# A change to a kernel

A Trainium2 kernel in raw Bass. Each change is traced through the code before it is run; then its result is given, and at the end why.

## The inputs

From the reference program:

~~~python
D_MODEL = 1024
BATCH = 1
SEQ = 256
DEPTH = 1
D_MIX = D_MODEL
D_CONV = D_MIX // 2
D_RET = D_MIX - D_CONV
N_RET_HEADS = 4
RET_HEAD_DIM = D_RET // N_RET_HEADS
CONV_WIDTH = 31
CHUNK = 128
D_FF = ((8 * D_MODEL // 3 + 255) // 256) * 256
D_PLE = 256
ROPE_BASE = 10000.0
EPS = 1e-6
D_IN = 2 * D_CONV + 4 * D_RET
DEPTH_2 = 2
GRID_W = 64
CTX_LEN = 256
N_MIXERS = 2
HEAD_DIM = 64
DA_HEADS = D_MODEL // (2 * HEAD_DIM)
NA_HEADS = D_MODEL // HEAD_DIM
NA_WIN_ROWS = 8
NA_WIN_COLS = 16
D_FF_2 = ((8 * D_MODEL + 3 * 256 - 1) // (3 * 256)) * 256
ROPE_THETA = 10000.0
Q_BLOCK = 128
_drawn_inputs = setup_inputs
def setup_inputs(seed=0):
    out = dict(first_inputs(seed))
    for name, value in second_inputs(seed + 1).items():
        if name != "x":
            out[name + "_2"] = value
    return out
def setup_inputs(seed=0):
    import zlib
    import numpy as np
    out = dict(_drawn_inputs(seed))
    spreads = {}
    factors = {'mix_pre_norm': 4.377,
     'conv_dw_b': 4.599,
     'conv_ln_w': 8.0,
     'conv_ln_b': 8.0,
     'mix_post_norm': 7.416,
     'ffn_pre_norm': 7.502,
     'ffn_post_norm': 8.0,
     'ple_post_norm': 8.0,
     'ada_b_2': 4.408,
     'norm_mix_2': 8.0,
     'norm_ffn_2': 5.067,
     'da_lambda_q1_2': 7.526,
     'da_lambda_k1_2': 8.0,
     'da_subln_2': 8.0,
     'na_rpb_2': 200.0,
     'norm_final_2': 23.274}
    for name, (base, spread) in spreads.items():
        noise = np.random.default_rng([zlib.crc32(name.encode()), seed]).standard_normal(out[name].shape)
        drawn = base * np.exp(spread * noise) if base else spread * noise
        out[name] = __import__('jax').numpy.asarray(drawn.astype(out[name].dtype))
    for name, factor in factors.items():
        out[name] = (out[name] * factor).astype(out[name].dtype)
    return out
~~~

## The kernel

This version passes the check below. Parts that the changes do not touch are left out, as marked.

~~~python
from contextlib import ExitStack
import numpy as np
import concourse.bass as bass
from concourse import mybir
F32 = mybir.dt.float32
F32R = mybir.dt.float32r
BF16 = mybir.dt.bfloat16
ALU = mybir.AluOpType
ACT = mybir.ActivationFunctionType
AX_X = mybir.AxisListType.X
P = 128
D = 1024
KT = D // P
SEQ = 256
NT = 2 * SEQ
FF = 2816
FT = FF // P
EPS = 1e-6
HALF = 4
SLOTS = 4
CONV_W = 31
CONV_T = 4
RET_H = 4
DA_H = 8
NA_H = 16
LAM_INIT = 0.2
NEG = -1.0e37
PHASES = [("in_u", 4), ("in_f", 6), ("in_v", 2), ("out", 4), ("gu", 22), ("dn", 12), ("pp", 1), ("pg", 4)]
for _l in range(2):
    PHASES += [(f"q{_l}", 4), (f"k{_l}", 4), (f"v{_l}", 4), (f"wo{_l}", 4), (f"gu{_l}", 22), (f"dn{_l}", 12)]
class Phase:
    def __init__(self, name, step0, steps, pair0):
        self.name, self.step0, self.steps, self.pair0 = name, step0, steps, pair0
        self.per_pair = 3 if name.startswith("dn") else 1
        self.body = 1 if name == "pp" else 2 * self.per_pair
        self.iters = steps // self.body
        self.pairs = 4 if name == "pp" else steps // self.per_pair
def plan():
    out, step, pair = {}, 0, 0
    for name, steps in PHASES:
        out[name] = ph = Phase(name, step, steps, pair)
        step += steps
        pair += ph.pairs
    return out, step
PH, STEPS = plan()
UNITS = 2 * STEPS
XL_COUNT = {"m0": 6 * KT, "f0": 8 * KT, "m1": 10 * KT, "f1": 11 * KT}
SUMMED = {"post1": "out", "fpost1": "dn", "ple1": "pg", "f0": "wo0", "m1": "dn0", "f1": "wo1", "final": "dn1"}
NORMS = ["pre1", "post1", "fpre1", "fpost1", "c0", "ple1", "m0", "f0", "m1", "f1", "final"]
PCOLS = [("mix_pre", KT), ("mix_post", KT), ("ffn_pre", KT), ("ffn_post", KT), ("ple_post", KT), ("final", KT),
         ("n_mix", 2 * KT), ("n_ffn", 2 * KT), ("ada_b", 96), ("conv_w", CONV_T * CONV_W), ("conv_b", CONV_T),
         ("ln_w", CONV_T), ("ln_b", CONV_T), ("subln", 1), ("lam", 256)]
PAT = {}
_at = 0
for _n, _w in PCOLS:
    PAT[_n] = (_at, _w)
    _at += _w
NPAR = _at
ADA_UNITS = 6 * D // P
ADA_SLOTS = 4
ADA_WOVEN = {"in_u": (3, 3, 0, 6)}
_at = 6
for _n, _per, _slots in (("out", 1, 2), ("gu", 1, 2), ("dn", 4, 4), ("pg", 2, 4), ("q0", 4, 4), ("k0", 3, 3), ("v0", 3, 3)):
    ADA_WOVEN[_n] = (_per, _slots, _at, _per * PH[_n].pairs)
    _at += _per * PH[_n].pairs
assert _at == 2 * ADA_UNITS and ADA_WOVEN["pg"][2] >= ADA_UNITS
def last_tenant(name, s):
    last = None
    for other, (_, slots, a0, units) in ADA_WOVEN.items():
        if other == name:
            return last
        if s < slots:
            last = max(a for a in range(a0, a0 + units) if (a - a0) % slots == s)
def slot_tenants(name, s):
    n = 0
    for other, (_, slots, _, units) in ADA_WOVEN.items():
        if other == name:
            return n
        n += units // slots if s < slots else 0
def build(nc, wall, wada, cond, xin, pin, par, tab, tab_ret, tab_rope, tab_mask, rpb, out):
    with ExitStack() as ctx:
        sems = {}
        def S(name):
            if name not in sems:
                sems[name] = ctx.enter_context(nc.semaphore(name))
            return sems[name]
        base = nc.sbuf_base
        base = (base + 31) // 32 * 32
        limit = nc.sbuf_usable_end
        arena_bytes = (limit - base) // 32 * 32
        ctx.enter_context(nc.sbuf_tensor("arena", [P, arena_bytes // 4], F32))
        cursor = [base]
        def at(name, shape, offset, dt=F32):
            size = 4 * int(np.prod(shape[1:]))
            assert offset + size <= base + arena_bytes, (name, offset + size - base - arena_bytes)
            return nc.alloc_sbuf_tensor_at(name, shape, dt, offset=offset)
        def sb(name, shape, dt=F32):
            o = cursor[0]
            cursor[0] = (o + 4 * int(np.prod(shape[1:])) + 31) // 32 * 32
            return at(name, shape, o, dt)
        class Region:
            def __init__(self, offset, size):
                self.o, self.end = offset, offset + size
            def take(self, name, shape, dt=F32):
                o = self.o
                self.o = (o + 4 * int(np.prod(shape[1:])) + 31) // 32 * 32
                assert self.o <= self.end, (name, self.o - self.end)
                return at(name, shape, o, dt)
        h = sb("h", [P, KT, NT])
        xs_at = cursor[0]
        xh = sb("xh", [P, KT, NT], F32R)
        xl = sb("xl", [P, KT, NT], F32R)
        y = sb("y", [P, KT, NT])
        y_at = cursor[0] - 4 * KT * NT
        raw = sb("raw", [P, SLOTS, HALF, 256])
        wh = sb("wh", [P, SLOTS, HALF, 256], F32R)
        wl = sb("wl", [P, SLOTS, HALF, 256], F32R)
        rstd = sb("rstd", [P, NT])
        prm = sb("prm", [P, NPAR])
        ones = sb("ones", [P, P])
        ident = sb("ident", [P, P])
        mod = sb("mod", [P, 2, 48, 2])
        gsc = sb("gsc", [P, 2, 2, KT, 2])
        lam4 = sb("lam4", [P, 8])
        eps = sb("eps", [P, 1])
        idle = sb("idle", [P, 1])
        big_at = cursor[0]
        BIG = 4 * FT * NT * 2
        assert big_at + BIG <= base + arena_bytes, big_at + BIG - base - arena_bytes
        sq = at("sq", [P, KT, NT], xs_at)
        fh = {SEQ: at("fh1", [P, FT, SEQ], big_at, F32R), NT: at("fh2", [P, FT, NT], big_at, F32R)}
        fl = {SEQ: at("fl1", [P, FT, SEQ], big_at + 4 * FT * SEQ, F32R),
              NT: at("fl2", [P, FT, NT], big_at + 4 * FT * NT, F32R)}
        sil = at("sil", [P, 2, NT], y_at)
        ft = at("ft", [P, 2, NT], y_at + 8 * NT)
        r = Region(big_at, BIG)
        u = r.take("u", [P, 16, SEQ])
        vb = r.take("vb", [P, 2, 512])
        up = r.take("up", [P, CONV_T, CONV_W - 1 + SEQ])
        cy = r.take("cy", [P, CONV_T, SEQ])
        sw = r.take("sw", [P, 8, SEQ])
        st = r.take("st", [P, RET_H, 384])
        on = r.take("on", [P, 2, RET_H, P])
        dt_ = r.take("dt_", [P, RET_H, 384])
        rcs = r.take("rcs", [P, 2, SEQ])
        ssq = r.take("ssq", [P, 8])
        csb = at("csb", [P, 2, D], big_at + BIG - 4 * D * (ADA_SLOTS + 2))
        ada = at("ada", [P, ADA_SLOTS, D], big_at + BIG - 4 * D * ADA_SLOTS)
        unread = nc.alloc_sbuf_tensor_at("unread", [P, D], BF16, offset=big_at + BIG - 4 * D * (ADA_SLOTS + 2) - 2 * D)
        assert r.o <= big_at + BIG - 4 * D * (ADA_SLOTS + 2) - 2 * D
        mix = at("mix", [P, KT, SEQ], y_at)
        r = Region(big_at, BIG)
        ptf = r.take("ptf", [P, 2, SEQ])
        pth = r.take("pth", [P, 2, SEQ], F32R)
        ptl = r.take("ptl", [P, 2, SEQ], F32R)
        ppo = r.take("ppo", [P, KT, SEQ])
        r = Region(big_at, BIG)
        qk = r.take("qk", [P, 2, KT, NT])
        vv = r.take("vv", [P, 4, D])
        rope = r.take("rope", [P, 2, SEQ])
        qkr = r.take("qkr", [P, 2, 2, NT])
        rtmp = r.take("rtmp", [P, 2, 2, SEQ])
        e2 = r.take("e2", [P, 2, 2, 512])
        pt = r.take("pt", [P, 2, 4, P])
        sm = r.take("sm", [P, 6, 16])
        osq = r.take("osq", [P, 2, P])
        ort = r.take("ort", [P, 4, DA_H])
        sww = at("sww", [P, 2, KT, SEQ], y_at)
        r = Region(big_at, BIG)
        q1 = r.take("q1", [P, KT, SEQ])
        k1 = r.take("k1", [P, KT, NT])
        v1 = r.take("v1", [P, 4, D])
        bias = r.take("bias", [P, 2, NA_H, SEQ])
        e1 = r.take("e1", [P, 2, 512])
        pt1 = r.take("pt1", [P, 2, 4, P])
        sm1 = r.take("sm1", [P, 8, 8])
        qks = r.take("qks", [P, 2, SEQ + NT])
        o1 = at("o1", [P, 2, D], y_at)
        mask = at("mask", [P, SEQ], y_at + 12 * D)
        ps = ctx.enter_context(nc.psum_tensor("ps", [P, 8, 512], F32))
        landed = [S(f"landed{k}") for k in range(SLOTS)]
        hi_ready, lo_ready = S("hi_ready"), S("lo_ready")
        units_done = S("units_done")
        ada_landed = [S(f"ada_landed{k}") for k in range(ADA_SLOTS)]
        ada_used = S("ada_used")
        bank_free = S("bank_free")
        def pair_banks(j, n, wide=False):
            if n == SEQ and wide:
                return ps[:, 2 * j:2 * j + 2, 0:SEQ]
            if n == SEQ:
                return ps[:, j, :].rearrange("p (a b) -> p a b", a=2)
            return ps[:, 2 * j:2 * j + 2, :]
        def tile_bank(j, o, n, wide=False):
            return ps[:, j, o * SEQ:o * SEQ + SEQ] if n == SEQ and not wide else ps[:, 2 * j + o, 0:n]
        csb_ps = (ps[:, 2:4, :], ps[:, 5:7, :])
        conv_ps = ps[:, 6:8, :].rearrange("p a (b c) -> p (a b) c", b=2)
        def par_ap(name, a=0, n=None):
            o, w = PAT[name]
            n = w - a if n is None else n
            return prm[:, o + a:o + a + n]
        def run(eng, ph, body, peel=0):
            if ph.iters - peel > 1:
                with eng.Fori(0, ph.iters - peel) as i:
                    body(i)
            elif ph.iters - peel == 1:
                body(0)
            for i in range(ph.iters - peel, ph.iters):
                body(i)
        def pair_done(eng, ph, i, pair):
            eng.wait_ge(units_done, i * (2 * ph.body) + (2 * ph.step0 + 2 * ph.per_pair * (pair + 1) + SLOTS))
        def steps(eng, iters, per, depth, step):
            for w in range(per):
                step(0, w)
            with eng.Fori(1, iters) as i:
                for w in range(per):
                    step(i, w)
            for w in range(depth):
                step(iters, w)
        def live(i, w, iters, per):
            return not isinstance(i, int) or 0 <= i * per + w < iters * per
        def square_sums(name, n):
            if n == SEQ:
                return sq[:, 0:2, SEQ:NT], sq[:, 2, SEQ:NT]
            home = sq if name == "m1" else y
            return home[:, 0:2, :], home[:, 2, :]
        def settled(eng):
            eng.wait_ge(S("x_in"), 16)
        class Link:
            def __init__(self, eng, name):
                self.eng, self.sem, self.n, self.off = eng, S(name), 0, 0
            def __call__(self, ins):
                self.n += 1
                ins.then_inc(self.sem, 1)
                self.eng.wait_ge(self.sem, self.off + self.n)
            def steps(self, iters, per, depth, links, step):
                def counted(i, w):
                    if not isinstance(i, int):
                        if w == 0:
                            self.n0, self.n = self.n, 0
                        self.off = i * links + (self.n0 - links)
                    step(i, w)
                    if not isinstance(i, int) and w == per - 1:
                        assert self.n == links, (self.n, links)
                        self.n, self.off = self.n0 + links * (iters - 1), 0
                steps(self.eng, iters, per, depth, counted)
        block = ctx.enter_context(nc.Block())
        @block.sync
        def _(sp):
            def load(u_, slot):
                sp.wait_ge(lo_ready, u_ + 1)
                sp.dma_start(raw[:, slot, :, :], wall[u_, :, :, :]).then_inc(landed[slot], 16)
            def load_ada(name, i, s):
                per, slots, a0, _ = ADA_WOVEN[name]
                n = 2 * per
                if s < slots and last_tenant(name, s) is not None:
                    sp.wait_ge(ada_used, last_tenant(name, s) + 1 + ADA_SLOTS)
                sp.wait_ge(ada_used, i * n + (a0 + s + 1 + ADA_SLOTS - slots))
                sp.dma_start(ada[:, s % slots, :], wada[i * n + (a0 + s), :, :]).then_inc(ada_landed[s % slots], 16)
            def stream(u0, u1, name=None):
                n = SLOTS if name is None else 4 * PH[name].per_pair
                a = 0 if name is None else 2 * ADA_WOVEN[name][0]
                if u1 - u0 >= n:
                    with sp.Fori(0, (u1 - u0) // n) as i:
                        for s in range(n):
                            load(i * n + (u0 + s), (u0 + s) % SLOTS)
                            for s_ in range(s * a // n, (s + 1) * a // n):
                                load_ada(name, i, s_)
                for u_ in range(u0 + (u1 - u0) // n * n, u1):
                    load(u_, u_ % SLOTS)
            sp.dma_start(h[:, :, 0:SEQ], xin[:, :, 0:SEQ]).then_inc(S("x_in"), 16)
            sp.dma_start(csb[:], bass.AP(cond.tensor, 0, [[0, P], [D, 2], [1, D]])).then_inc(S("cond_in"), 16)
            for s in range(2):
                load(s, s)
            sp.dma_start(prm[:], par).then_inc(S("prm_in"), 16)
            sp.dma_start(ident[:], tab).then_inc(S("tab_in"), 16)
            sp.dma_start(dt_[:], tab_ret[:, 0:RET_H * 384].rearrange("p (a b) -> p a b", a=RET_H))\
                .then_inc(S("ret_in"), 16)
            sp.dma_start(rcs[:], tab_ret[:, RET_H * 384:].rearrange("p (a b) -> p a b", a=2))\
                .then_inc(S("ret_in"), 16)
            for u_ in range(2, 2 * PH["in_u"].steps):
                load(u_, u_ % SLOTS)
                if u_ >= 2:
                    load_ada("in_u", 0, u_ - 2)
            sp.dma_start(h[:, :, SEQ:NT], xin[:, :, SEQ:NT]).then_inc(S("ctx_in"), 16)
            at_ = 2 * PH["in_u"].steps
            for name in list(ADA_WOVEN)[1:]:
                if at_ < 2 * PH[name].step0:
# ... lines 288 to 291 left out
            for k in range(0, KT, 4):
                sp.wait_ge(S("final_ready"), k + 4)
                sp.dma_start(out[:, k:k + 4, :], y[:, k:k + 4, 0:SEQ]).then_inc(S("stored"), 16)
            sp.wait_ge(S("stored"), 32)
        @block.gpsimd
        def _(pool):
            def low(u_, slot):
                pool.wait_ge(hi_ready, u_ + 1)
                nc.gpsimd.tensor_tensor(wl[:, slot, :, :], raw[:, slot, :, :], wh[:, slot, :, :].bitcast(F32),
                                        ALU.subtract).then_inc(lo_ready, 1)
# ... lines 302 to 304 left out
            def lows(u0, u1):
                with pool.Fori(0, (u1 - u0) // SLOTS) as i:
                    for s in range(SLOTS):
                        low(i * SLOTS + (u0 + s), (u0 + s) % SLOTS)
                for u_ in range(u0 + (u1 - u0) // SLOTS * SLOTS, u1):
                    low(u_, u_ % SLOTS)
# ... lines 311 to 325 left out
            pool.wait_ge(S("swap_in"), 8 * 16)
            pool.wait_ge(bank_free, PH["v0"].pair0 + 2)
            with pool.Fori(0, DA_H // 2) as i:
                for hh in range(2):
# ... lines 330 to 349 left out
        def _(act):
            def high(u_, n, slot):
                act.wait_ge(landed[slot], n * 16)
                act.wait_ge(units_done, u_ + 1)
                nc.scalar.activation(wh[:, slot, :, :], raw[:, slot, :, :], ACT.Copy).then_inc(hi_ready, 1)
            def high_step(ph, i, j):
                for half in range(2):
                    c = 2 * (ph.step0 + j + 1) + half
                    if isinstance(i, int) and c + 2 * ph.body * i >= UNITS:
                        return
                    high(i * (2 * ph.body) + c, i * (2 * ph.body // SLOTS) + (c // SLOTS + 1), c % SLOTS)
            def stream_only(ph, peel=0):
                def body(i):
                    for j in range(ph.body):
                        high_step(ph, i, j)
                run(act, ph, body, peel)
            preloads = [0]
            def preload(func):
                if preloads[0]:
                    act.wait_ge(S("preloaded"), preloads[0])
                nc.scalar.activation(idle[:], eps[:], func).then_inc(S("preloaded"), 1)
                preloads[0] += 1
            def root(name, n, t0=0):
                preload(ACT.Sqrt)
                act.wait_ge(S("sum_ready"), NORMS.index(name) + 1)
                nc.scalar.activation(rstd[:, t0:n], ps[:, 4, t0:n], ACT.Sqrt, scale=1.0 / D, bias=eps[:, 0:1])\
                    .then_inc(S("root_ready"), 1)
            def norm(name, src, n, h_count=None, t0=0):
                for k in range(KT):
                    if h_count is not None:
                        act.wait_ge(S("h_ready"), h_count + k + 1)
                    nc.scalar.activation(sq[:, k, t0:n], src[:, k, t0:n], ACT.Square).then_inc(S("sq_ready"), 1)
                root(name, n, t0)
            def split(sem, count0, src, n, scale=None):
                for k in range(KT):
                    act.wait_ge(S(sem), count0 + k + 1)
                    nc.scalar.activation(xh[:, k, 0:n], src[:, k, 0:n], ACT.Copy,
                                         scale=1.0 if scale is None else scale[:, k:k + 1]).then_inc(S("xh_ready"), 1)
            def split_shifted(count0, l, shift, n):
                for k in range(KT):
                    act.wait_ge(S("xr_ready"), count0 + k + 1)
                    for c in range(n // SEQ):
                        t = slice(c * SEQ, c * SEQ + SEQ)
                        nc.scalar.activation(xh[:, k, t], y[:, k, t], ACT.Identity,
                                             bias=mod[:, l, 8 * shift + k, c:c + 1]).then_inc(S("xh_ready"), 1)
# ... lines 395 to 399 left out
            act.wait_ge(S("cond_in"), 16)
            nc.scalar.activation(csb[:], csb[:], ACT.Silu).then_inc(S("cond_ready"), 1)
            act.wait_ge(S("consts"), 2)
            root("pre1", SEQ)
# ... lines 404 to 406 left out
            def take(ph, i, j, dst, src, func):
                pair_done(act, ph, i, j)
                act.wait_ge(bank_free, i * 2 + (ph.pair0 + j + 2))
                settled(act)
                nc.scalar.activation(dst, src, func).then_inc(bank_free, 1)
# ... lines 412 to 418 left out
            def take_qkg(i):
                gate = isinstance(i, int)
                if gate:
                    act.wait_ge(bank_free, PH["in_f"].pair0 + 4 + 2)
                    for half in range(2):
                        a, b = slice(64 * half, 64 * half + 64), slice(64 - 64 * half, 128 - 64 * half)
                        act.dma_start(sw[a, :, :], u[b, 4:12, :]).then_inc(S("ret_swap"), 16)
                for j in range(2):
                    high_step(PH["in_f"], i, j)
                    take(PH["in_f"], i, j, u[:, bass.ds(i * 4 + (2 * j + 4), 2), :], pair_banks(j, SEQ),
                         ACT.Silu if gate else ACT.Copy)
# ... lines 430 to 449 left out
            for c in range(CONV_T):
                nc.scalar.activation(mix[:, c, :], cy[:, c, :], ACT.Silu, scale=par_ap("ln_w", c, 1),
                                     bias=par_ap("ln_b", c, 1)).then_inc(S("mix_conv"), 1)
                act.wait_ge(S("mix_conv"), c + 1)
                nc.scalar.activation(xh[:, c, 0:SEQ], mix[:, c, :], ACT.Copy).then_inc(S("xh_ready"), 1)
            act.wait_ge(S("mix_ret"), 1)
            for c in range(CONV_T, KT):
                nc.scalar.activation(xh[:, c, 0:SEQ], mix[:, c, :], ACT.Copy).then_inc(S("xh_ready"), 1)
            act.wait_ge(S("cond_ready"), 1)
            act.wait_ge(S("ret_on"), 1)
            act.wait_ge(S("ln_root"), 1)
            for c in range(2):
                nc.scalar.activation(csb_ps[c], csb[:, c, :].rearrange("p (a b) -> p a b", a=2), ACT.Copy)\
                    .then_inc(S("cond_psum"), 1)
            stream_only(PH["out"])
            root("post1", SEQ)
            norm("fpre1", h, SEQ, 0)
            split("xr_ready", KT, y, SEQ, par_ap("ffn_pre"))
            def gate_up(ph, n, f0):
                def body(i):
                    for j in range(2):
                        high_step(ph, i, j)
                        pair_done(act, ph, i, j)
                        act.wait_ge(S("f_lo"), i * 2 + (f0 + j + 1))
                        nc.scalar.activation(sil[:, j, 0:n], tile_bank(j, 0, n), ACT.Silu).then_inc(S("silu_ready"), 1)
                        act.wait_ge(bank_free, i * 2 + (ph.pair0 + j + 3))
                        settled(act)
                        nc.scalar.activation(fh[n][:, i * 2 + j, :], ft[:, j, 0:n], ACT.Copy).then_inc(S("f_hi"), 1)
                preload(ACT.Silu)
                run(act, ph, body)
# ... lines 480 to 486 left out
            act.wait_ge(S("p_in"), 16)
            nc.scalar.activation(pth[:], ptf[:], ACT.Copy).then_inc(S("p_hi"), 1)
            high_step(PH["pp"], 0, 0)
            split("h_ready", KT, h, SEQ)
            def gate_e(i):
                ph = PH["pg"]
                for j in range(2):
                    high_step(ph, i, j)
                    pair_done(act, ph, i, j)
                    act.wait_ge(bank_free, i * 2 + (ph.pair0 + j + 1))
                    nc.scalar.activation(sil[:, j, :].rearrange("p (a b) -> p a b", a=2),
                                         pair_banks(j, SEQ), ACT.Sigmoid).then_inc(S("sigm_ready"), 1)
# ... lines 499 to 502 left out
            for l in range(2):
# ... lines 504 to 509 left out
                if l == 1:
                    act.wait_ge(S("xl_ready"), XL_COUNT["m1"])
                    act.dma_start(mask[:], tab_mask).then_inc(S("mask_in"), 16)
                    for t in range(2):
# ... lines 514 to 520 left out
                if l == 0:
                    act.wait_ge(bank_free, PH["v0"].pair0 + 2)
                    for b in range(4):
                        src, dst = slice(32 * b, 32 * b + 32), slice(32 * (b ^ 1), 32 * (b ^ 1) + 32)
# ... lines 525 to 528 left out
                if l == 0:
                    def exps(v, q, k3, r6):
                        act.wait_ge(S("pt_psum"), v + 1)
                        for m in range(2):
                            act.wait_ge(S("s_max"), v + 1)
                            for t in range(1 if k3 < 2 else 2):
                                c = slice(0, 512) if k3 < 2 else slice(t * 256, t * 256 + 256)
                                nc.scalar.activation(e2[:, q, m, c], ps[:, 2 * q + m, c], ACT.Exp, scale=0.125,
                                                     bias=sm[:, r6, 2 * t + m:2 * t + m + 1],
                                                     accum_out=sm[:, r6, 4 + 2 * t + m:5 + 2 * t + m])\
                                    .then_inc(S("e_ready"), 2 if k3 < 2 else 1)
                    def probs(v, q):
                        act.wait_ge(S("pt_psum"), v + 3)
                        act.wait_ge(S("pv_done"), v + 1)
                        nc.scalar.activation(pt[:, q, :, :], ps[:, 4 + q, :].rearrange("p (a b) -> p a b", a=4), ACT.Copy)\
                            .then_inc(S("pt_ready"), 1)
# ... lines 545 to 557 left out
                    def step(i, w):
                        if live(i, w - 4, DA_H // 2, 6):
                            u_ = w - 4
                            take_o(i * 6 + u_, i * 2 + u_ // 3, u_ % 2, u_ % 3, u_ % 6)
                        if live(i, w - 2, DA_H // 2, 6):
                            probs(i * 6 + (w - 2), w % 2)
                        if live(i, w, DA_H // 2, 6):
                            exps(i * 6 + w, w % 2, w % 3, w)
# ... lines 566 to 568 left out
                    for t in range(4):
                        for b in range(2):
                            act.wait_ge(S("o_t"), 2 * t + b + 1)
                            nc.scalar.activation(xh[:, 4 * b:4 * b + 4, t * P:t * P + P],
                                                 ps[:, b + 2 * (t % 2), :].rearrange("p (a b) -> p a b", a=4), ACT.Copy,
                                                 scale=par_ap("subln")).then_inc(S("oh_ready"), 1)
                else:
                    def nprobs(v, q):
                        act.wait_ge(S("npt_psum"), v + 3)
                        act.wait_ge(S("npv_done"), v + 1)
                        nc.scalar.activation(pt1[:, q, :, :], ps[:, 4 + q, :].rearrange("p (a b) -> p a b", a=4), ACT.Copy)\
                            .then_inc(S("npt_ready"), 1)
                    act.wait_ge(bank_free, PH["wo1"].pair0 + 2)
                    def step(i, w):
                        if live(i, w - 2, KT // 2, 8):
                            nprobs(i * 8 + (w - 2), w % 2)
                        if live(i, w, KT // 2, 8):
                            q = w % 2
                            act.wait_ge(S("npt_psum"), i * 8 + (w + 1))
                            act.wait_ge(S("ns_max"), i * 8 + (w + 1))
                            nc.scalar.activation(e1[:, q, :], ps[:, q, :], ACT.Exp, bias=sm1[:, w, 1:2],
                                                 accum_out=sm1[:, w, 2:3]).then_inc(S("ne_ready"), 1)
                    steps(act, KT // 2, 8, 2, step)
                    for t in range(2):
                        for b in range(2):
                            act.wait_ge(S("no_t"), 2 * t + b + 1)
                            nc.scalar.activation(xh[:, 4 * b:4 * b + 4, t * P:t * P + P].rearrange("p a (r c) -> p a r c", c=64),
                                                 ps[:, b + 2 * t, :].rearrange("p (a r c) -> p a r c", a=4, c=64)[:, :, :, ::-1],
                                                 ACT.Copy)\
                                .then_inc(S("oh_ready"), 1)
                n = NT if l == 0 else SEQ
                stream_only(PH[f"wo{l}"])
                root(f"f{l}", n)
                split_shifted((3 + 2 * l) * KT, l, 3, n)
                gate_up(PH[f"gu{l}"], n, FT * (l + 1))
                stream_only(PH[f"dn{l}"], peel=l)
            root("final", SEQ)
        @block.tensor
        def _(pe):
            def unit_ready(ph, i, j, half):
                c = 2 * (ph.step0 + j) + half
                pe.wait_ge(lo_ready, i * (2 * ph.body) + (c + 1 + SLOTS))
                return c % SLOTS
            def banks_ready(ph, i, pair):
                pe.wait_ge(bank_free, i * 2 + (ph.pair0 + pair + 1))
            def three(o, wa, wb, xa, xb, start, stop):
                nc.tensor.matmul(o, wa, xa, start=start, stop=False, skip_group_check=True)
                nc.tensor.matmul(o, wa, xb, start=False, stop=False, skip_group_check=True)
                return nc.tensor.matmul(o, wb, xa, start=False, stop=stop, skip_group_check=True)
            def features(ph, n, a=xh, b=xl, ktiles=KT, fresh=None, wide=False):
                def body(i):
                    for j in range(ph.body):
# ... lines 621 to 623 left out
                        for half in range(2):
                            slot = unit_ready(ph, i, j, half)
                            k0 = 2 * HALF * (j % ph.per_pair) + HALF * half
                            for o in range(2):
                                c = slice(o * P, o * P + P)
                                for kk in range(min(HALF, ktiles - k0)):
                                    k = k0 + kk
                                    if fresh and o == 0 and pair == 0:
                                        sem, n0, each = fresh
                                        pe.wait_ge(S(sem), n0 + each * (k + 1))
                                    mm = three(tile_bank(pair, o, n, wide), wh[:, slot, kk, c], wl[:, slot, kk, c],
                                               a[:, k, 0:n], b[:, k, 0:n], k == 0 and (n == NT or wide or o == 0), k == ktiles - 1)
                            mm.then_inc(units_done, 1)
                run(pe, ph, body)
# ... lines 638 to 732 left out
            for l in range(2):
# ... lines 734 to 739 left out
                if l == 0:
                    def scores(v, hh, k3, q):
# ... lines 742 to 752 left out
                        mm.then_inc(S("s_ready"), 1)
                    def turn(v, q):
                        pe.wait_ge(S("p_ready"), v + 1)
                        pe.wait_ge(S("pt_ready"), v + 1)
                        for t in range(4):
                            mm = nc.tensor.transpose(ps[:, 4 + q, t * P:t * P + P], e2[:, q, 0, t * P:t * P + P], ident[:])
                        mm.then_inc(S("pt_psum"), 1)
                    def values(v, head, k3, q):
                        pe.wait_ge(S("pt_ready"), v + 3)
                        pe.wait_ge(S("o_taken"), v + 1)
                        for t in range(1 if k3 < 2 else 2):
                            for c in range(4 if k3 < 2 else 2):
                                mm = nc.tensor.matmul(ps[:, 6 + q, t * P:t * P + P], pt[:, q, 2 * t + c, :],
                                                      vv[:, c if k3 < 2 else 2 + c, bass.ds(head * P, P)], start=c == 0,
                                                      stop=c == (3 if k3 < 2 else 1))
                        mm.then_inc(S("pv_done"), 1)
                    def step(i, w):
                        if live(i, w, DA_H // 2, 6):
                            if w % 3 == 0:
                                pe.wait_ge(S("qkr_ready"), i * 2 + (w // 3 + 1))
                            scores(i * 6 + w, w // 3, w % 3, w % 2)
                        if live(i, w - 2, DA_H // 2, 6):
                            turn(i * 6 + (w - 2), w % 2)
                        if live(i, w - 3, DA_H // 2, 6):
                            values(i * 6 + (w - 3), i * 2 + (w - 3) // 3, w % 3, (w - 3) % 2)
# ... lines 778 to 789 left out
                    def nturn(v, q):
                        pe.wait_ge(S("ne_ready"), v + 3)
                        pe.wait_ge(S("npt_ready"), v + 1)
                        for c in range(4):
                            mm = nc.tensor.transpose(ps[:, 4 + q, c * P:c * P + P], e1[:, q, c * P:c * P + P], ident[:])
                        mm.then_inc(S("npt_psum"), 1)
                    def nvalues(v, tile, q):
                        pe.wait_ge(S("npt_ready"), v + 3)
                        pe.wait_ge(S("no_taken"), v + 1)
                        for c in range(4):
                            mm = nc.tensor.matmul(ps[:, 6 + q, 0:P], pt1[:, q, c, :],
                                                  v1[:, c, bass.ds(tile * P, P)], start=c == 0, stop=c == 3)
                        mm.then_inc(S("npv_done"), 1)
# ... lines 803 to 830 left out
        def _(dve):
            link = Link(dve, "dve_link")
            V = nc.vector
# ... lines 834 to 839 left out
                V.tensor_tensor(y[:, m, 0:64], par_ap("lam", 128 * m, 64), par_ap("lam", 128 * m + 64, 64), ALU.mult)\
# ... lines 841 to 844 left out
            def recip(name, n, t0=0):
                dve.wait_ge(S("root_ready"), NORMS.index(name) + 1)
                link(V.reciprocal(rstd[:, t0:n], rstd[:, t0:n]))
            def lagged(first, then, lag):
                for k in range(KT + lag):
                    if k < KT:
                        first(k)
                    if k >= lag:
                        then(k - lag)
            def scale_in(src, n, gain):
                def scaled(k):
                    V.tensor_tensor(y[:, k, 0:n], src[:, k, 0:n], rstd[:, 0:n], ALU.mult).then_inc(S("xr_ready"), 1)
                def low(k):
                    xh_count[0] += 1
                    dve.wait_ge(S("xh_ready"), xh_count[0])
                    V.scalar_tensor_tensor(xl[:, k, 0:n], y[:, k, 0:n], gain[:, k:k + 1], xh[:, k, 0:n].bitcast(F32),
                                           ALU.mult, ALU.subtract).then_inc(S("xl_ready"), 1)
                lagged(scaled, low, 2)
            def modulate(l, w, n):
                parts = [slice(c * SEQ, c * SEQ + SEQ) for c in range(n // SEQ)]
                def scaled(k):
                    for c, t in enumerate(parts):
                        ins = V.scalar_tensor_tensor(y[:, k, t], h[:, k, t], gsc[:, l, w, k, c:c + 1], rstd[:, t],
                                                     ALU.mult, ALU.mult)
                    ins.then_inc(S("xr_ready"), 1)
                def low(k):
                    for c, t in enumerate(parts):
                        xh_count[0] += 1
                        dve.wait_ge(S("xh_ready"), xh_count[0])
                        V.scalar_tensor_tensor(xl[:, k, t], y[:, k, t], mod[:, l, 24 * w + k, c:c + 1],
                                               xh[:, k, t].bitcast(F32), ALU.add, ALU.subtract).then_inc(S("xl_ready"), 1)
                lagged(scaled, low, 2)
            mod_flat = mod[:].rearrange("p l t c -> p (l t) c")
            def condition(ph, i, j):
                if ph.name not in ADA_WOVEN:
                    return
                per, slots, a0, _ = ADA_WOVEN[ph.name]
                in_psum = ph.name in ("out", "gu", "dn", "pg")
                if in_psum:
                    dve.wait_ge(S("cond_psum"), 2)
                for s in range(per * j, per * j + per):
                    dve.wait_ge(ada_landed[s % slots],
                                i * (16 * 2 * per // slots) + 16 * (slot_tenants(ph.name, s % slots) + s // slots + 1))
                    at_ = bass.ds(i * (2 * per) + (a0 + s), 1)
                    dve.wait_ge(ada_used, i * (2 * per) + (a0 + s + ADA_SLOTS))
                    both = [csb_ps[c] if in_psum else csb[:, c, :].rearrange("p (a b) -> p a b", a=2) for c in range(2)]
                    junk = unread[:].rearrange("p (a b) -> p a b", a=2)
                    unit = ada[:, s % slots, :].rearrange("p (a b) -> p a b", a=2)
                    V.scalar_tensor_tensor(junk, unit, 1.0, both[0], ALU.mult, ALU.mult,
                                           accum_out=mod_flat[:, at_, 0]).then_inc(S("ada_half"), 1)
                    dve.wait_ge(S("ada_half"), i * (2 * per) + (a0 + s + 1))
                    ins = V.scalar_tensor_tensor(junk, unit, 1.0, both[1], ALU.mult, ALU.mult,
                                                 accum_out=mod_flat[:, at_, 1])
                    ins.then_inc(ada_used, 1)
            def modulation(l):
                dve.wait_ge(ada_used, (l + 1) * ADA_UNITS + ADA_SLOTS)
                bias_ = par_ap("ada_b", l * ADA_UNITS, ADA_UNITS)
                link(V.tensor_tensor(mod[:, l, :, :], mod[:, l, :, :],
                                     bias_.unsqueeze(2).to_broadcast([P, ADA_UNITS, 2]), ALU.add))
                for w, name in enumerate(("n_mix", "n_ffn")):
                    V.scalar_tensor_tensor(gsc[:, l, w, :, :], mod[:, l, 8 + 24 * w:16 + 24 * w, :], 1.0,
                                           par_ap(name, l * KT, KT).unsqueeze(2).to_broadcast([P, KT, 2]),
                                           ALU.add, ALU.mult).then_inc(S("gsc_ready"), 1)
                dve.wait_ge(S("gsc_ready"), 2 * (l + 1))
            def low_of(src, n):
                for k in range(KT):
                    xh_count[0] += 1
                    dve.wait_ge(S("xh_ready"), xh_count[0])
                    V.tensor_tensor(xl[:, k, 0:n], src[:, k, 0:n], xh[:, k, 0:n].bitcast(F32), ALU.subtract)\
                        .then_inc(S("xl_ready"), 1)
            def add_normed(src, gain):
                def scaled(k):
                    V.scalar_tensor_tensor(src[:, k, 0:SEQ], src[:, k, 0:SEQ], gain[:, k:k + 1], rstd[:, 0:SEQ],
                                           ALU.mult, ALU.mult).then_inc(S("post_scaled"), 1)
                def add(k):
                    post[0] += 1
                    dve.wait_ge(S("post_scaled"), post[0])
                    V.tensor_tensor(h[:, k, 0:SEQ], h[:, k, 0:SEQ], src[:, k, 0:SEQ], ALU.add).then_inc(S("h_ready"), 1)
                lagged(scaled, add, 1)
            def clear_sums(name, n):
                if name is not None:
                    V.memset(square_sums(name, n)[1], 0.0).then_inc(S("acc_ready"), 1)
            def add_squares(name, n, ph, i, j, src):
                if name is None:
                    return
                m = list(SUMMED).index(name)
                new, acc = square_sums(name, n)
                dve.wait_ge(bank_free, i * 2 + (ph.pair0 + j + 3))
                dve.wait_ge(S("acc_ready"), i * 4 + (9 * m + 2 * j + 1))
                V.tensor_tensor(new, src, src, ALU.mult).then_inc(S("sq_new"), 1)
                dve.wait_ge(S("sq_new"), i * 2 + (4 * m + j + 1))
                V.tensor_tensor(acc, acc, new[:, 0, :], ALU.add).then_inc(S("acc_ready"), 1)
                dve.wait_ge(S("acc_ready"), i * 4 + (9 * m + 2 * j + 2))
                V.tensor_tensor(acc, acc, new[:, 1, :], ALU.add).then_inc(S("acc_ready"), 1)
            post = [0]
            def take(ph, n, dst, falling=False, norm=None, scale=1.0, wide=False):
                def body(i):
                    for j in range(2):
                        condition(ph, i, j)
                        pair_done(dve, ph, i, j)
                        src, to = pair_banks(j, n, wide), dst[:, bass.ds(i * 4 + 2 * j, 2), 0:n]
                        if falling:
                            src = src.rearrange("p a (r c) -> p a r c", c=64)[:, :, :, ::-1]
                            to = to.rearrange("p a (r c) -> p a r c", c=64)
                        V.tensor_scalar(to, src, scale, None, ALU.mult).then_inc(bank_free, 1)
                        add_squares(norm, n, ph, i, j, to)
                clear_sums(norm, n)
                run(dve, ph, body)
            def take_tokens(ph, tiles, dst):
                def body(i):
                    for j in range(2):
                        condition(ph, i, j)
                        pair_done(dve, ph, i, j)
                        V.tensor_scalar(dst[:, :, bass.ds(i * 512 + 256 * j, 256)],
                                        ps[:, 2 * j:2 * j + tiles // 2, :].rearrange("p a (b c) -> p (a b) c", b=2),
                                        1.0, None, ALU.mult).then_inc(bank_free, 1)
                run(dve, ph, body)
            def take_gated(ph, n, l, w, norm):
                def body(i):
                    for j in range(2):
                        pair_done(dve, ph, i, j)
                        for o in range(2):
                            for c in range(n // SEQ):
                                t = slice(c * SEQ, c * SEQ + SEQ)
                                k = i * 4 + (2 * j + o)
                                g = mod[:, l, bass.ds(i * 4 + (2 * j + o + 16 + 24 * w), 1), c:c + 1].rearrange("p a b -> p (a b)")
                                hk = h[:, bass.ds(k, 1), t].rearrange("p a b -> p (a b)")
                                ins = V.scalar_tensor_tensor(hk, tile_bank(j, o, n)[:, t], g, hk, ALU.mult, ALU.add)
                        ins.then_inc(bank_free, 1)
                        add_squares(norm, n, ph, i, j, h[:, bass.ds(i * 4 + 2 * j, 2), 0:n])
                clear_sums(norm, n)
                run(dve, ph, body)
            def gate_up(ph, n, f0):
                def body(i):
                    for j in range(2):
                        condition(ph, i, j)
                        dve.wait_ge(S("f_lo"), i * 2 + (f0 + j + 1))
                        dve.wait_ge(S("silu_ready"), i * 2 + (f0 + j + 1))
                        V.tensor_tensor(ft[:, j, 0:n], sil[:, j, 0:n], tile_bank(j, 1, n), ALU.mult).then_inc(bank_free, 1)
                        dve.wait_ge(S("f_hi"), i * 2 + (f0 + j + 1))
                        f1 = bass.ds(i * 2 + j, 1)
                        V.tensor_tensor(fl[n][:, f1, :].rearrange("p a b -> p (a b)"), ft[:, j, 0:n],
                                        fh[n][:, f1, :].rearrange("p a b -> p (a b)").bitcast(F32),
                                        ALU.subtract).then_inc(S("f_lo"), 1)
                run(dve, ph, body)
# ... lines 990 to 1067 left out
            def gated_e(i):
                ph = PH["pg"]
                for j in range(2):
                    condition(ph, i, j)
                    dve.wait_ge(S("sigm_ready"), i * 2 + (j + 1))
                    pp2 = ppo[:, bass.ds(i * 4 + 2 * j, 2), :]
                    V.tensor_tensor(pp2, pp2, sil[:, j, :].rearrange("p (a b) -> p a b", a=2), ALU.mult).then_inc(bank_free, 1)
                    add_squares("ple1", SEQ, ph, i, j, pp2)
# ... lines 1076 to 1113 left out
                    def step(i, w):
                        if live(i, w - 1, DA_H // 2, 6):
                            combine(i * 6 + (w - 1), (w - 1) % 2, (w - 1) % 3, (w - 1) % 6)
                        if live(i, w, DA_H // 2, 6):
                            maxima(i * 6 + w, w % 2, w % 3, w)
# ... lines 1119 to 1143 left out
                    def nmax(i, w):
                        q, t, r8 = w % 2, w % 2, w
                        dve.wait_ge(S("ns_ready"), i * 8 + (w + 9))
                        head = bass.ds(i * 4 + w // 2, 1)
                        link(V.tensor_tensor(ps[:, q, 0:SEQ], ps[:, q, 0:SEQ], bias[:, t, head, :].rearrange("p a b -> p (a b)"),
                                             ALU.add))
                        link(V.tensor_reduce(sm1[:, r8, 0:1], ps[:, q, :], AX_X, ALU.max))
                        V.tensor_scalar(sm1[:, r8, 1:2], sm1[:, r8, 0:1], -1.0, None, ALU.mult).then_inc(S("ns_max"), 1)
                    def ntake(i, w):
                        q, t, r8, hh = w % 2, w % 2, w % 8, w // 2 % 2
                        dve.wait_ge(S("npv_done"), i * 8 + (w + 3))
                        link(V.reciprocal(sm1[:, r8, 3:4], sm1[:, r8, 2:3]))
                        V.tensor_scalar(o1[:, t, bass.ds(i * 256 + (w // 2) * 64, 64)], ps[:, 6 + q, hh * 64:hh * 64 + 64], sm1[:, r8, 3:4], None,
                                        ALU.mult).then_inc(S("no_taken"), 1)
                    def step(i, w):
                        if live(i, w - 4, KT // 2, 8):
                            ntake(i, w - 4)
                        if live(i, w, KT // 2, 8):
                            nmax(i, w)
# ... lines 1163 to 1179 left out
def tiles_of(w):
    k, n = w.shape
    w = w.reshape(k // 1024, 2, HALF, P, n // 256, 256)
    return np.ascontiguousarray(w.transpose(4, 0, 1, 3, 2, 5)).reshape(-1, P, HALF, 256)
def feature_tiles(v):
    return np.ascontiguousarray(v.T.reshape(-1, P, v.shape[0]).transpose(1, 0, 2))
def gate_up_tiles(g, u):
    both = np.stack([g.reshape(D, FT, P), u.reshape(D, FT, P)], axis=2)
    return tiles_of(both.reshape(D, 2 * FF))
def down_tiles(w):
    padded = np.zeros((3 * 1024, D), w.dtype)
    padded[:FF] = w
    return tiles_of(padded)
def shape_tables():
# ... lines 1194 to 1213 left out
    rope_[:, 0] = np.tile(np.cos(half), (2, 1))
    rope_[:, 1] = np.tile(np.sin(half) * sign, (2, 1))
# ... lines 1216 to 1218 left out
    mask_ = np.tile(np.where(inside, 0.0, NEG)[::-1], (2, 4)).astype(f)
    return tab, ret, rope_, mask_
def axial_order():
    one = np.concatenate([np.arange(0, 16), np.arange(32, 48), np.arange(16, 32), np.arange(48, 64)])
    return (np.arange(0, D, 64)[:, None] + one[None, :]).ravel()
def kernel(**inputs):
# ... lines 1225 to 1239 left out
        gu = g["ffn_w_gate_up_2"][l]
        parts += [gate_up_tiles(gu[:, :FF], gu[:, FF:]), down_tiles(g["ffn_w_down_2"][l])]
    wall = np.concatenate(parts)
    wada = g["ada_w_2"].transpose(0, 2, 1).reshape(2 * ADA_UNITS, P, D)
# ... lines 1244 to 1246 left out
    lam = np.concatenate([g["da_lambda_q1_2"][0], g["da_lambda_k1_2"][0], g["da_lambda_q2_2"][0], g["da_lambda_k2_2"][0]])
# ... lines 1248 to 1261 left out
    for name in arrays:
        a = arrays[name] = np.ascontiguousarray(arrays[name])
        args.append(nc.dram_tensor(name, a.shape, mybir.dt.from_np(a.dtype), kind="ExternalInput").ap())
    args.append(nc.dram_tensor("out_0", (P, KT, SEQ), F32, kind="ExternalOutput").ap())
# ... lines 1266 to 1270 left out
~~~

## The check

Each version is built for the chip and then run in the instruction-level simulator with its race detector on. The run must end, and the outputs must be finite and agree with the reference within bounds. A version can fail by a data race, a semaphore race, a deadlock, NaN or inf, wrong values, a read of memory that it has not written, or a refusal by the build. The simulator fills memory that was never written with NaN and refuses most reads of bytes that still belong to an earlier tile.

## Change 1, to the kernel above

~~~diff
--- before.py
+++ after.py
@@ -60,7 +60,7 @@
 ADA_SLOTS = 4
 ADA_WOVEN = {"in_u": (3, 3, 0, 6)}
 _at = 6
-for _n, _per, _slots in (("out", 1, 2), ("gu", 1, 2), ("dn", 4, 4), ("pg", 2, 4), ("q0", 4, 4), ("k0", 3, 3), ("v0", 3, 3)):
+for _n, _per, _slots in (("out", 1, 2), ("gu", 1, 2), ("dn", 4, 4), ("pg", 1, 2), ("gu0", 2, 2)):
     ADA_WOVEN[_n] = (_per, _slots, _at, _per * PH[_n].pairs)
     _at += _per * PH[_n].pairs
 assert _at == 2 * ADA_UNITS and ADA_WOVEN["pg"][2] >= ADA_UNITS
@@ -116,7 +116,6 @@
         wh = sb("wh", [P, SLOTS, HALF, 256], F32R)
         wl = sb("wl", [P, SLOTS, HALF, 256], F32R)
         rstd = sb("rstd", [P, NT])
-        prm = sb("prm", [P, NPAR])
         ones = sb("ones", [P, P])
         ident = sb("ident", [P, P])
         mod = sb("mod", [P, 2, 48, 2])
@@ -127,6 +126,8 @@
         big_at = cursor[0]
         BIG = 4 * FT * NT * 2
         assert big_at + BIG <= base + arena_bytes, big_at + BIG - base - arena_bytes
+        prm_at = (big_at + BIG + 31) // 32 * 32
+        prm = at("prm", [P, NPAR], prm_at)
         sq = at("sq", [P, KT, NT], xs_at)
         fh = {SEQ: at("fh1", [P, FT, SEQ], big_at, F32R), NT: at("fh2", [P, FT, NT], big_at, F32R)}
         fl = {SEQ: at("fl1", [P, FT, SEQ], big_at + 4 * FT * SEQ, F32R),
@@ -144,10 +145,13 @@
         dt_ = r.take("dt_", [P, RET_H, 384])
         rcs = r.take("rcs", [P, 2, SEQ])
         ssq = r.take("ssq", [P, 8])
-        csb = at("csb", [P, 2, D], big_at + BIG - 4 * D * (ADA_SLOTS + 2))
-        ada = at("ada", [P, ADA_SLOTS, D], big_at + BIG - 4 * D * ADA_SLOTS)
-        unread = nc.alloc_sbuf_tensor_at("unread", [P, D], BF16, offset=big_at + BIG - 4 * D * (ADA_SLOTS + 2) - 2 * D)
-        assert r.o <= big_at + BIG - 4 * D * (ADA_SLOTS + 2) - 2 * D
+        csb = at("csb", [P, 2, D], big_at + BIG - 8 * D)
+        ada = at("ada", [P, ADA_SLOTS, D], big_at + BIG - 8 * D - 4 * D * ADA_SLOTS)
+        ada_late = at("ada_late", [P, 2, D], y_at + 8 * D)
+        spare = (prm_at + 4 * PAT["lam"][0] + 31) // 32 * 32
+        spare = (prm_at + 4 * PAT["lam"][0] + 31) // 32 * 32
+        unread = nc.alloc_sbuf_tensor_at("unread", [P, D], BF16, offset=spare)
+        assert r.o <= big_at + BIG - 8 * D - 4 * D * ADA_SLOTS and spare + 2 * D <= base + arena_bytes
         mix = at("mix", [P, KT, SEQ], y_at)
         r = Region(big_at, BIG)
         ptf = r.take("ptf", [P, 2, SEQ])
@@ -165,6 +169,7 @@
         sm = r.take("sm", [P, 6, 16])
         osq = r.take("osq", [P, 2, P])
         ort = r.take("ort", [P, 4, DA_H])
+        assert r.o <= big_at + BIG - 8 * D
         sww = at("sww", [P, 2, KT, SEQ], y_at)
         r = Region(big_at, BIG)
         q1 = r.take("q1", [P, KT, SEQ])
@@ -193,6 +198,9 @@
         def tile_bank(j, o, n, wide=False):
             return ps[:, j, o * SEQ:o * SEQ + SEQ] if n == SEQ and not wide else ps[:, 2 * j + o, 0:n]
         csb_ps = (ps[:, 2:4, :], ps[:, 5:7, :])
+        csb_late = (ps[:, 4:6, :], ps[:, 6:8, :])
+        def ada_slot(name, s):
+            return ada_late[:, s, :] if name == "gu0" else ada[:, s, :]
         conv_ps = ps[:, 6:8, :].rearrange("p a (b c) -> p (a b) c", b=2)
         def par_ap(name, a=0, n=None):
             o, w = PAT[name]
@@ -255,7 +263,9 @@
                 if s < slots and last_tenant(name, s) is not None:
                     sp.wait_ge(ada_used, last_tenant(name, s) + 1 + ADA_SLOTS)
                 sp.wait_ge(ada_used, i * n + (a0 + s + 1 + ADA_SLOTS - slots))
-                sp.dma_start(ada[:, s % slots, :], wada[i * n + (a0 + s), :, :]).then_inc(ada_landed[s % slots], 16)
+                if name == "gu0" and s == 0:
+                    sp.wait_ge(S("xl_ready"), XL_COUNT["f0"])
+                sp.dma_start(ada_slot(name, s % slots), wada[i * n + (a0 + s), :, :]).then_inc(ada_landed[s % slots], 16)
             def stream(u0, u1, name=None):
                 n = SLOTS if name is None else 4 * PH[name].per_pair
                 a = 0 if name is None else 2 * ADA_WOVEN[name][0]
@@ -600,6 +610,10 @@
                 stream_only(PH[f"wo{l}"])
                 root(f"f{l}", n)
                 split_shifted((3 + 2 * l) * KT, l, 3, n)
+                if l == 0:
+                    for c in range(2):
+                        nc.scalar.activation(csb_late[c], csb[:, c, :].rearrange("p (a b) -> p a b", a=2), ACT.Copy)\
+                            .then_inc(S("cond_psum"), 1)
                 gate_up(PH[f"gu{l}"], n, FT * (l + 1))
                 stream_only(PH[f"dn{l}"], peel=l)
             root("final", SEQ)
@@ -879,17 +893,18 @@
                 if ph.name not in ADA_WOVEN:
                     return
                 per, slots, a0, _ = ADA_WOVEN[ph.name]
-                in_psum = ph.name in ("out", "gu", "dn", "pg")
+                in_psum = ph.name != "in_u"
                 if in_psum:
-                    dve.wait_ge(S("cond_psum"), 2)
+                    dve.wait_ge(S("cond_psum"), 4 if ph.name == "gu0" else 2)
+                home = csb_late if ph.name == "gu0" else csb_ps
                 for s in range(per * j, per * j + per):
                     dve.wait_ge(ada_landed[s % slots],
                                 i * (16 * 2 * per // slots) + 16 * (slot_tenants(ph.name, s % slots) + s // slots + 1))
                     at_ = bass.ds(i * (2 * per) + (a0 + s), 1)
                     dve.wait_ge(ada_used, i * (2 * per) + (a0 + s + ADA_SLOTS))
-                    both = [csb_ps[c] if in_psum else csb[:, c, :].rearrange("p (a b) -> p a b", a=2) for c in range(2)]
+                    both = [home[c] if in_psum else csb[:, c, :].rearrange("p (a b) -> p a b", a=2) for c in range(2)]
                     junk = unread[:].rearrange("p (a b) -> p a b", a=2)
-                    unit = ada[:, s % slots, :].rearrange("p (a b) -> p a b", a=2)
+                    unit = ada_slot(ph.name, s % slots).rearrange("p (a b) -> p a b", a=2)
                     V.scalar_tensor_tensor(junk, unit, 1.0, both[0], ALU.mult, ALU.mult,
                                            accum_out=mod_flat[:, at_, 0]).then_inc(S("ada_half"), 1)
                     dve.wait_ge(S("ada_half"), i * (2 * per) + (a0 + s + 1))
~~~

### Trace

1. The hunks in order.
 - `ADA_WOVEN`: `pg` becomes (1, 2); `q0`, `k0` and `v0` go, `gu0` (2, 2) comes.
 - `prm` moves behind `BIG`, at `prm_at`.
 - `csb` and `ada` trade places at the end of `BIG`; `ada_late` sits at `y_at + 8 * D`; `unread` sits over the `lam` columns of `prm` (`spare` is computed twice).
 - A new assert bounds the attention region.
 - `csb_late` takes PSUM banks 4-7; `ada_slot` selects the buffer.
 - `load_ada` on SP gains a wait on `xl_ready` for `gu0`, s == 0.
 - ACT copies `csb` into `csb_late` before `gate_up` for l == 0, raising `cond_psum`.
 - `condition` on DVE picks `home` and waits 4 for `gu0`.

2. Unit counts. Pairs: in_u 4, out 4, gu 22, dn 12/3 = 4, pg 4, gu0 22. Units: 6 + 4 + 22 + 16 = 48, then pg 4 gives 52, then gu0 2*22 = 44 gives 96. Both parts of the assert hold, with `pg` starting at 48. For `modulation(1)` the wait is 100, reachable only in gu0's last pair. Its call lies in left-out lines; its results are needed by `m1`, after gu0.

3. Slot counts. `slot_tenants("gu0", 0)` = 2 + 2 + 11 + 4 + 2 = 21. The first `condition` of gu0 waits `ada_landed[0]` >= 16*22, the 22nd landing. Per iteration each slot gets two landings, and the stride 16*2*2/2 = 32 agrees. At i = 10, s = 3 the slot-1 wait is 320 + 16*23 = 688 = 43 landings, and 21 + 22 = 43. For reuse, s = 2 waits `ada_used` >= 52+2+1+4-2 = 57, which is units 0..52 used; unit 52 held slot 0. These close.

4. Space. 4*16384 for h, xh, xl, y, plus 3*16384 for raw, wh, wl = 114688; rstd 2048, ones and ident 1024, mod 768, gsc 256, lam4/eps/idle 96: 118880. `BIG` = 4*22*512*2 = 90112, so `prm_at` is base + 208992. `PAT["lam"][0]` = 313, 1252 bytes rounded to 1280; `unread` takes 2048 more and ends at base + 212320. The Trainium skill's SBUF page gives about 208 KiB usable (212992), so 672 bytes less the base remain. The old layout ended at 211296. The exact base is not printed; the total fits if it is small.

5. Attention region: 32768+16384+2048+8192+4096+8192+4096+384+1024+128 = 77312, against 90112 - 8192 = 81920. `csb` survives the l = 0 attention. In gu0, `fl2` ends on `csb`'s bytes, but only tiles 18 to 21, written late, after `csb_late` is filled and waited for at `cond_psum` >= 4. Closed.

6. `ada_late` spans y_at + 8192 to +16384. `sil` takes 0 to 4096 and `ft` 4096 to 8192, so gu0's own buffers are clear of it. The earlier tenant is f0's `y`, read by ACT's `split_shifted` and DVE's `low`; each `low` waits for `xh_ready`, so the last f0 `xl_ready` covers both readers. `csb_late` uses banks 4-7, while gu0 at n = NT uses banks 0-3 (2j+o). The new copies follow root("f0"), which reads bank 4, and are ordered behind that read by `split_shifted`'s `xr_ready` waits, since DVE's `recip` waits for `root_ready` first. No conflict is found.

7. What value does `XL_COUNT["f0"]` = 8*8 = 64 stand for? Increments of `xl_ready`: pre1 8, mix 8, fpre1 8, `low_of` for the gate 8, making 32; m0 at NT has two parts per k, 16, making 48 = `XL_COUNT["m0"]`. f0 adds 16, making 64; m1 adds 16, making 80; f1 adds 8, making 88. The table therefore holds counts after each norm, consistent with the `mask` load into `y` waiting for `m1`. So 64 is met only after all f0 lows are done.

8. Can SP afford to stop there? In `stream` for gu0, n = 4*1 = 4 and a = 2*2 = 4, so s = 0 does `load(u0)` and then `load_ada("gu0", 0, 0)`; `load(u0+1)` comes only after that. Within `load_ada`, `sp.wait_ge(S("xl_ready"), XL_COUNT["f0"])` stops the SP program until 64. The calling lines 288-291 are left out, but the printed `if at_ < 2*PH[name].step0` and the per-phase index of `condition` put u0 at `2*PH["gu0"].step0`. At the stop, no unit beyond u0 has been loaded.

9. What must happen before 64? f0's lows on DVE wait for `xh_ready` from `split_shifted(...)`, which in ACT's program follows `stream_only(PH["wo0"])` and `root("f0", n)`. wo0 has 4 steps, body 2, iters 2, peel 0. `high_step` works one step ahead: `c = 2 * (ph.step0 + j + 1) + half`. Trip i = 0: steps 1 and 2 of wo0. Trip i = 1: j = 0 gives step 3; j = 1 gives step0 + 4 = gu0's first step, units u0 and u0+1.

10. The second of those calls is `high(u0+1, ...)`, beginning `act.wait_ge(landed[slot], n * 16)` with n = c // 4 + 1, exactly the landing of u0+1 on its slot. Could an earlier load satisfy it? Unit c is load number c // 4 + 1 on slot c % 4, so only u0+1's own DMA brings the count. Could that DMA be issued elsewhere? All weight loads in print come from SP's `load` in unit order, and SP stands before it.

11. The cycle: SP waits for `xl_ready` 64; that needs DVE's f0 lows, which need ACT's `split_shifted`; ACT is held at `landed` for u0+1; that DMA lies behind SP's wait. At that moment `xl_ready` is at most 48. Had the wait stood after `load(u0+1)`, wo0's prefetch would have been satisfied, so it is the position at s = 0 that matters. The other gates on that path, `lo_ready` and `units_done`, concern units up to u0-1 and do not break the cycle.

12. Remaining place: `unread` over `lam`. The `lam` read at line 834 is on DVE, ahead of the first `condition` as printed; parts are left out, so the ordering there is not settled further.

13. Weighing. The space assert is close but depends on an unprinted base. The cycle between SP's new wait and ACT's one-step prefetch is met on every schedule, before gu0 begins. The forecast is that the run stops with SP, ACT, DVE and PE waiting for each other: a deadlock.

Verdict before the run: it deadlocks (chance of passing: 6 in 100).

### Result

The version deadlocked.

~~~text
DeadlockException: Deadlock detected!
simulate(): machine quiescent with 53 timeline(s) still parked — deadlock:
  core 0 I-2090: parked on SemWait { wait: SyncWait { sync_type: semaphore, id: 103, ant_name: Some("landed3"), wait_mode: sem_ge_reg, wait_value: None, wait_reg: Some("Activation_tmp_2069") }, receive_overhead_ns: 4 }
  core 0 I-5005: parked on SemWait { wait: SyncWait { sync_type: semaphore, id: 119, ant_name: Some("xl_ready"), wait_mode: sem_ge_imm, wait_value: Some(50), wait_reg: None }, receive_overhead_ns: 29 }
~~~

## Why change 1 failed

Another version passed the same check. Against the failing version:

~~~diff
--- before.py
+++ after.py
@@ -149,7 +149,6 @@
         ada = at("ada", [P, ADA_SLOTS, D], big_at + BIG - 8 * D - 4 * D * ADA_SLOTS)
         ada_late = at("ada_late", [P, 2, D], y_at + 8 * D)
         spare = (prm_at + 4 * PAT["lam"][0] + 31) // 32 * 32
-        spare = (prm_at + 4 * PAT["lam"][0] + 31) // 32 * 32
         unread = nc.alloc_sbuf_tensor_at("unread", [P, D], BF16, offset=spare)
         assert r.o <= big_at + BIG - 8 * D - 4 * D * ADA_SLOTS and spare + 2 * D <= base + arena_bytes
         mix = at("mix", [P, KT, SEQ], y_at)
@@ -273,7 +272,11 @@
                     with sp.Fori(0, (u1 - u0) // n) as i:
                         for s in range(n):
                             load(i * n + (u0 + s), (u0 + s) % SLOTS)
-                            for s_ in range(s * a // n, (s + 1) * a // n):
+                            if name == "gu0":
+                                turn = ((), (0,), (1,), (2, 3))[s]
+                            else:
+                                turn = range(s * a // n, (s + 1) * a // n)
+                            for s_ in turn:
                                 load_ada(name, i, s_)
                 for u_ in range(u0 + (u1 - u0) // n * n, u1):
                     load(u_, u_ % SLOTS)
~~~

The rule that decides the case comes from the code: each engine runs its printed program in order, and a wait that depends on something issued later in the same chain never clears. `load_ada` on SP gained `sp.wait_ge(S("xl_ready"), XL_COUNT["f0"])`, that is 64, and runs right after `load(u0)`, before `load(u0+1)`. Steps sum to 71 before gu0, so u0 is 142 and u0+1 is 143, slot 143 % 4 = 3.

ACT prefetches one step ahead: the last trip of `stream_only(PH["wo0"])` calls `high` for units 142 and 143 and waits for `landed3` at 36*16 = 576, which only that load supplies. `root("f0", n)` and `split_shifted` for f0 follow it, so `root_ready` and `xh_ready` do not rise for f0, DVE's lows cannot run and `xl_ready` stays below 50.

The message names exactly `landed3` on a register wait, and `xl_ready` at 50 = 48 + 2, likely PE's first wait on that count in gu0, after `unit_ready`. Neither SP nor DVE is among the two printed entries; their part follows from the code.

The repair's `turn = ((), (0,), (1,), (2, 3))[s]` issues load 143 first and breaks the cycle, a cure. A chip would likely hang too: the Trainium skill's hang page lists unsatisfiable semaphore waits as a cause (not run).

The trace in hindsight. The forecast was right, by the real cause. Steps 8 to 11 decided it: SP's stop after unit u0, ACT's one-step prefetch, and `landed` for u0+1, which recounts to `landed3`. No step that the verdict rests on is found false; step 12 gives a wrong line number, since by the left-out markers the printed `lam` read is line 840, not 834. Step 7's 8 for mix, step 8's start of the gu0 stream and step 12's order rested partly on left-out lines; `landed3` and the 50 agree with the first two. The passing version keeps `unread` over `lam` and the tight layout of step 4, so the build accepts the space and the checker found no fault in the overlap; that settles nothing for a chip.

To carry over. When a wait is added inside an in-order DMA issue stream that also carries a prefetched input, check whether the producer of the waited count must first receive a load queued behind that wait, one prefetch step ahead included.
